# A change to a kernel

A Trainium2 kernel in Tile. Each change is traced through the code before it is run; then its result is given, and at the end why.

## The inputs

From the reference program:

~~~python
D_MODEL = 1024
BATCH = 1
SEQ = 256
DEPTH = 1
GRID_W = 64
CTX_LEN = 256
NH_M = 4
DQK_M = D_MODEL // 8
DV_M = D_MODEL // 4
MLSTM_CHUNK = 128
NH_D = 8
DH_D = D_MODEL // 16
Q_BLOCK = 128
ROPE_BASE = 10000.0
N_EXPERTS = 32
TOP_K = 4
D_FF = D_MODEL
SWIGLU_LIMIT = 7.0
SWIGLU_ALPHA = 1.702
EXPERT_BLOCK = 128
NORM_EPS = 1e-6
SPLIT_SIZES = (NH_M * DQK_M, NH_M * DQK_M, NH_M * DV_M, 4 * NH_M, NH_M * DV_M,
               NH_D * 2 * DH_D, NH_D * 2 * DH_D, NH_D * 2 * DH_D, D_MODEL, D_MODEL)
IN_COLS = sum(SPLIT_SIZES)
kernel_name = 'hybrid_mlstm_diffattn_moe_dit'
_drawn_inputs = setup_inputs
def setup_inputs(seed: int = 0) -> dict:
    key = jax.random.key(seed)
    ks = jax.random.split(key, 24)
    def nrm(k, shape, scale):
        return jax.random.normal(k, shape, jnp.float32) * scale
    L = DEPTH
    gate_base = jnp.array([0.0, 3.0, 0.0, 3.0], jnp.float32)[None, :, None]
    return {
        'x': nrm(ks[0], (BATCH, SEQ, D_MODEL), 1.0),
        'c': nrm(ks[1], (BATCH, D_MODEL), 1.0),
        'ctx': nrm(ks[2], (BATCH, CTX_LEN, D_MODEL), 1.0),
        'c_ctx': nrm(ks[3], (D_MODEL,), 1.0),
        'ada_w': nrm(ks[4], (L, D_MODEL, 6 * D_MODEL), 0.5 * D_MODEL ** -0.5),
        'ada_b': nrm(ks[5], (L, 6 * D_MODEL), 0.02),
        'norm1_g': 1.0 + nrm(ks[6], (L, D_MODEL), 0.02),
        'norm2_g': 1.0 + nrm(ks[7], (L, D_MODEL), 0.02),
        'w_in': nrm(ks[8], (L, D_MODEL, IN_COLS), D_MODEL ** -0.5),
        'mlstm_gate_b': (gate_base + nrm(ks[9], (L, 4, NH_M), 0.1)).reshape(L, 4 * NH_M),
        'mlstm_norm_g': 1.0 + nrm(ks[10], (L, NH_M, DV_M), 0.02),
        'diff_lambda': nrm(ks[11], (L, 4, DH_D), 0.1),
        'diff_norm_g': 1.0 + nrm(ks[12], (L, NH_D, 2 * DH_D), 0.02),
        'w_branch_a': nrm(ks[13], (L, NH_M * DV_M, D_MODEL), (NH_M * DV_M) ** -0.5),
        'w_branch_b': nrm(ks[14], (L, NH_D * 2 * DH_D, D_MODEL), (NH_D * 2 * DH_D) ** -0.5),
        'w_out': nrm(ks[15], (L, D_MODEL, D_MODEL), D_MODEL ** -0.5),
        'router_w': nrm(ks[16], (L, D_MODEL, N_EXPERTS), D_MODEL ** -0.5),
        'router_b': nrm(ks[17], (L, N_EXPERTS), 0.01),
        'exp_w1': nrm(ks[18], (L, N_EXPERTS, D_MODEL, 2 * D_FF), D_MODEL ** -0.5),
        'exp_b1': nrm(ks[19], (L, N_EXPERTS, 2 * D_FF), 0.01),
        'exp_w2': nrm(ks[20], (L, N_EXPERTS, D_FF, D_MODEL), D_FF ** -0.5),
        'exp_b2': nrm(ks[21], (L, N_EXPERTS, D_MODEL), 0.01),
        'final_norm_g': 1.0 + nrm(ks[22], (D_MODEL,), 0.02),
    }
def setup_inputs(seed=0):
    import zlib
    import numpy as np
    out = dict(_drawn_inputs(seed))
    spreads = {}
    factors = {'norm1_g': 4.405,
     'norm2_g': 2.976,
     'mlstm_norm_g': 8.0,
     'diff_lambda': 3.401,
     'diff_norm_g': 7.324,
     'router_b': 5.248,
     'exp_b1': 8.0,
     'exp_b2': 61.249,
     'final_norm_g': 8.2}
    for name, (base, spread) in spreads.items():
        noise = np.random.default_rng([zlib.crc32(name.encode()), seed]).standard_normal(out[name].shape)
        drawn = base * np.exp(spread * noise) if base else spread * noise
        out[name] = jnp.asarray(drawn.astype(out[name].dtype))
    for name, factor in factors.items():
        out[name] = (out[name] * factor).astype(out[name].dtype)
    return out
~~~

## The kernel

This version passes the check below. Parts that the changes do not touch are left out, as marked.

~~~python
from contextlib import ExitStack
import numpy as np
import concourse.bass as bass
import concourse.tile as tile
from concourse import mybir
from concourse.bass import ds
from concourse._compat import with_exitstack
F32 = mybir.dt.float32
F32R = mybir.dt.float32r
BF16 = mybir.dt.bfloat16
I32 = mybir.dt.int32
AF = mybir.ActivationFunctionType
OP = mybir.AluOpType
AX = mybir.AxisListType
PSUM = bass.MemoryType.PSUM
DRAM = bass.MemoryType.DRAM
D = 1024
KT = D // 128
T = 256
CTX = 256
E = 32
CAP = 64
EPS = 1e-6
LAM_INIT = 0.2
NEG = -1.0e30
R1, R2, LOOK = 4, 14, 2
PER_M, PER_D = 5, 5
FAR = 4096.0
ORDER = (1, 2, 3, 12, 0, 0, 0, 0, 5, 6, 10, 7, 4, 11, 8, 9, 13, 14)
C_MQ, C_MK, C_MV, C_G, C_O, C_DQ, C_DK, C_DV, C_P8, C_P9 = (
    0, 512, 1024, 2048, 2064, 3088, 4112, 5136, 6160, 7184)
K_ID, K_TRI, K_IOTA, K_FOLD = 0, 128, 256, 320
K_N = 352
F_MF, F_MB, F_COS, F_SIN = 0, 256, 512, 768
F_N = 1024
SWAP16 = [(i + 16) % 32 for i in range(32)]
def const_blocks():
# ... lines 38 to 52 left out
    for ch in range(128):
        ang = ((row if ch % 64 < 32 else col) * inv[ch % 16]).astype(np.float32)
        f[ch, F_COS:F_COS + 256] = np.cos(ang)
        f[ch, F_SIN:F_SIN + 256] = np.sin(ang) * (-1.0 if ch % 32 < 16 else 1.0)
    return c, f
class Work:
    def __init__(self):
        self.live = []
    def add(self, gen):
        self.live.append(gen)
        return gen
    def tick(self):
        for g in list(self.live):
            if next(g, self) is self:
                self.live.remove(g)
    def finish(self, name, named):
        while name not in named or named[name] in self.live:
            self.tick()
def pipe(units, period):
    units, live, t = list(units), [], 0
    while units or live:
        if units and t % period == 0:
            live.append(units.pop(0))
        for g in list(live):
            if next(g, pipe) is pipe:
                live.remove(g)
        t += 1
        yield
@with_exitstack
def hybrid_layer(ctx: ExitStack, tc, a, out, dbg=None):
    nc = tc.nc
    mm = nc.tensor.matmul
    tr = nc.tensor.transpose
    dve, act, pool = nc.vector, nc.scalar, nc.gpsimd
    ENG = mybir.EngineType
    ctx.enter_context(tc.manual_schedule())
    def dump(name, ap):
        if dbg and name in dbg:
            nc.gpsimd.dma_start(dbg[name], ap)
    def lanes(ap):
        return ap.bitcast(F32)
    def rsqrt(y, v, t):
        dve.tensor_scalar(y.bitcast(I32), v.bitcast(I32), -0.5, 1597463007.0, op0=OP.mult, op1=OP.add)
        dve.tensor_tensor(out=t, in0=y, in1=y, op=OP.mult)
        dve.tensor_tensor(out=t, in0=t, in1=v, op=OP.mult)
        dve.scalar_tensor_tensor(t, t, -10.0 / 3.0, t, op0=OP.add, op1=OP.mult)
        dve.scalar_tensor_tensor(y, t, 5.0, y, op0=OP.add, op1=OP.mult)
        dve.tensor_tensor(out=t, in0=y, in1=y, op=OP.mult)
        dve.scalar_tensor_tensor(t, t, -27.0 / 1024.0, v, op0=OP.mult, op1=OP.mult)
        dve.scalar_tensor_tensor(y, t, 0.5625, y, op0=OP.add, op1=OP.mult)
    def rstd_of(pool_, ssq, n, shape, name):
        v = pool_.tile(shape, F32, name=name + "v", bufs=1)
        y = pool_.tile(shape, F32, name=name + "y", bufs=1)
        t = pool_.tile(shape, F32, name=name + "t", bufs=1)
        dve.tensor_scalar(v, ssq, 1.0 / n, EPS, op0=OP.mult, op1=OP.add)
        rsqrt(y, v, t)
        return y
    def bcast(dst, src, off=0, n=D):
        nc.gpsimd.dma_start(dst, bass.AP(tensor=src.tensor, offset=src.offset + off, ap=[[0, 128], [1, n]]))
    keep = ctx.enter_context(tc.tile_pool(name="keep", bufs=1))
    ring = ctx.enter_context(tc.tile_pool(name="ring", bufs=R1))
    dram = ctx.enter_context(tc.tile_pool(name="dram", bufs=1, space=DRAM))
    def piece(src_ap, k, n, pool_=None, tile_=None):
        w = tile_ if tile_ is not None else (pool_ or ring).tile([128, 2048], F32, name="w", tag="w")
        v = w[:, 0:k * n].rearrange("p (k n) -> p k n", k=k)
        nc.sync.dma_start(v, src_ap)
        return v
    fr = ExitStack()
    early = ctx.enter_context(tc.tile_pool(name="early", bufs=1))
    four = fr.enter_context(tc.tile_pool(name="four", bufs=3))
    tmp2 = fr.enter_context(tc.tile_pool(name="tmp2", bufs=6))
    big = fr.enter_context(tc.tile_pool(name="big", bufs=9))
    stg = fr.enter_context(tc.tile_pool(name="stg", bufs=3))
    sm = fr.enter_context(tc.tile_pool(name="sm", bufs=1))
    upool = fr.enter_context(tc.tile_pool(name="upool", bufs=1))
    ps_acc = ctx.enter_context(tc.tile_pool(name="ps_acc", bufs=4, space=PSUM))
    ps_s = fr.enter_context(tc.tile_pool(name="ps_s", bufs=1, space=PSUM))
    ps_p = fr.enter_context(tc.tile_pool(name="ps_p", bufs=2, space=PSUM))
    def b8(shape, name, dtype=F32):
        return big.tile(shape, dtype, name=name, tag="b8")
    def f4(shape, name):
        return four.tile(shape, F32, name=name, tag="f4")
    def t2(shape, name):
        return tmp2.tile(shape, F32, name=name, tag="t2")
    def acc():
        return ps_acc.tile([128, 512], F32, name="acc", tag="acc")
    def pp():
        return ps_p.tile([128, 512], F32, name="pp", tag="pp")
    cst = keep.tile([128, K_N], F32, name="cst")
    x1 = keep.tile([128, 2, D], F32, name="x1")
    u2 = keep.tile([128, 2, D], F32, name="u2")
    gate = keep.tile([128, 2, E], F32, name="gate")
    sel = keep.tile([128, 2, E], BF16, name="sel")
    posm = keep.tile([128, 2, E], F32, name="posm")
    cnt = keep.tile([1, 1], I32, name="cnt")
    ones = keep.tile([128, 128], F32, name="ones")
    ident = cst[:, K_ID:K_ID + 128]
    fcst = early.tile([128, F_N], F32, name="fcst", tag="ea")
    cc = sm.tile([128, KT, 2], F32, name="cc")
    nc.sync.dma_start(cc, a["cT"])
    nc.sync.dma_start(cst, a["consts"])
    nc.sync.dma_start(x1, a["x"].rearrange("(m p) d -> p m d", p=128))
    xc = b8([128, 2, D], "xc")
    nc.sync.dma_start(xc, a["ctx"].rearrange("(m p) d -> p m d", p=128))
    small = {}
    def load_small(*names):
        for n in names:
            small[n] = sm.tile(list(a[n].shape), F32, name=n)
            nc.sync.dma_start(small[n], a[n])
    load_small("ng1T", "ada_bT")
    sil = sm.tile([128, KT, 32], F32, name="sil")
    pool.memset(sil, 0.0)
    pool.memset(ones, 1.0)
    trib = sm.tile([128, 128], BF16, name="trib")
    oneb = sm.tile([128, 128], BF16, name="oneb")
    B2T = sm.tile([128, KT], F32, name="B2T")
    th = sm.tile([128, KT, 2], F32, name="th")
    act.activation(th, cc, AF.Tanh, scale=0.5)
    dve.tensor_scalar(cc, cc, 0.5, None, op0=OP.mult)
    dve.scalar_tensor_tensor(sil[:, :, 0:2], th, 1.0, cc, op0=OP.add, op1=OP.mult)
    ssq = sm.tile([128, 4], F32, name="ssq1")
    xm = [xc[:, 0], xc[:, 1], x1[:, 0], x1[:, 1]]
    for m in (2, 3, 0, 1):
        j = f4([128, D], "junk")
        if m % 2 == 0:
            act.activation(j, xm[m], AF.Square, accum_out=ssq[:, m:m + 1])
        else:
            dve.scalar_tensor_tensor(j, xm[m], 1.0, xm[m], op0=OP.mult, op1=OP.mult, accum_out=ssq[:, m:m + 1])
    rs1 = rstd_of(sm, ssq, D, [128, 4], "rs1")
    dg = [t2([128, 128], "dg") for m in range(4)]
    for m in range(4):
        dve.tensor_scalar(dg[m], ident, rs1[:, m:m + 1], None, op0=OP.mult)
    S0 = ps_s.tile([128, 2, 512], F32, name="S", tag="S")
    A1 = sm.tile([128, 2, KT], F32, name="A1")
    B1 = sm.tile([128, 2, KT], F32, name="B1")
    ng1, abT = small["ng1T"], small["ada_bT"]
    pool.tensor_scalar(abT[:, 1], abT[:, 1], 1.0, None, op0=OP.add)
    quarters = [(j, h) for j in range(4) for h in range(2)]
    aw = {}
    def ada_load(n):
        for _ in range(n):
            if quarters:
                j, h = quarters.pop(0)
                w = ring.tile([128, 2048], F32, name="w", tag="w")
                v = w.rearrange("p (k s n) -> p k s n", k=4, s=2)
                for s in range(2):
                    nc.sync.dma_start(v[:, :, s], a["ada_w"][512 * h:512 * h + 512, 1024 * s + 256 * j:1024 * s + 256 * j + 256]
                                      .rearrange("(k p) n -> p k n", p=128))
                aw[j, h] = v
    def ada_first(j):
        q = slice(128 * j, 128 * j + 128)
        for h in range(2):
            for kk in range(4):
                k = 4 * h + kk
                for g in range(4):
                    mm(S0[32 * g:32 * g + 32, 0, q], sil[:, k, :], aw[j, h][:, kk, g // 2, 128 * (g % 2):128 * (g % 2) + 128],
                       start=(k == 0), stop=(k == KT - 1))
        mod = t2([128, 128], "mod0")
        act.copy(mod, S0[:, 0, q])
        tr(S0[:, 1, q], mod, ident)
        pv = S0[:, 1, q].rearrange("p (g b s) -> p s g b", g=2, b=2)
        c = slice(2 * j, 2 * j + 2)
        over = lambda v: v[:, None, c].to_broadcast([128, 2, 2])
        dve.tensor_tensor(out=A1[:, :, c], in0=pv[:, 0:2, 1], in1=over(abT[:, 1]), op=OP.add)
        dve.tensor_tensor(out=B1[:, :, c], in0=pv[:, 0:2, 0], in1=over(abT[:, 0]), op=OP.add)
        dve.tensor_tensor(out=A1[:, :, c], in0=A1[:, :, c], in1=over(ng1), op=OP.mult)
    uh = upool.tile([128, KT, 512], F32R, name="uh")
    ul = upool.tile([128, KT, 512], F32R, name="ul")
    us, xt = {}, {}
    def xpose(k):
        xt[k] = pp()
        for m in range(4):
            mm(xt[k][:, m * 128:(m + 1) * 128], xm[m][:, k * 128:(k + 1) * 128], dg[m], start=True, stop=True)
    def u_first(k):
        us[k] = t2([128, 512], "u")
        for m, s in ((0, slice(256, 512)), (1, slice(0, 256))):
            if k % 2 == 0:
                dve.tensor_scalar(us[k][:, s], xt[k][:, s], A1[:, m, k:k + 1], B1[:, m, k:k + 1],
                                  op0=OP.mult, op1=OP.add)
            else:
                act.activation(us[k][:, s], xt[k][:, s], AF.Identity, scale=A1[:, m, k:k + 1], bias=B1[:, m, k:k + 1])
    def u_second(k):
        act.copy(uh[:, k], us[k])
        dve.tensor_tensor(out=ul[:, k], in0=us[k], in1=lanes(uh[:, k]), op=OP.subtract)
    work = Work()
    mrow = dram.tile([8, 512], F32, name="mrow")
    def ada_rest():
        adab = f4([128, 2, 512], "adab")
        for b in range(2):
            nc.sync.dma_start(adab[:, b, :], bass.AP(tensor=a["ada_b"].tensor, offset=a["ada_b"].offset + 2048 * b + 2048,
                                                     ap=[[512, 4], [0, 32], [1, 512]]))
        for b in (1, 2):
            sums = b8([128, 4, 512], "sums")
            for k in range(KT):
                w = piece(a["ada_w"][k * 128:(k + 1) * 128, 2048 * b:2048 * b + 2048].rearrange("p (k n) -> p k n", k=4),
                          4, 512)
                yield
                for g in range(4):
                    if k == 0:
                        dve.tensor_scalar(sums[:, g], w[:, g], sil[:, k, 0:1], None, op0=OP.mult)
                    else:
                        dve.scalar_tensor_tensor(sums[:, g], w[:, g], sil[:, k, 0:1], sums[:, g], op0=OP.mult, op1=OP.add)
                    if g % 2:
                        yield
            ps = pp()
            for g in range(4):
                mm(ps[32 * g:32 * g + 32], ones[:, 0:32], sums[:, g], start=True, stop=True)
            m = t2([128, 512], "mod")
            dve.tensor_tensor(out=m, in0=ps, in1=adab[:, b - 1, :], op=OP.add)
            nc.gpsimd.dma_start(mrow[4 * b - 4:4 * b], m[0:128:32])
    Gc = sm.tile([128, 4, 64], F32, name="Gc")
    enm = sm.tile([128, 2, 64], F32, name="enm")
    gG = early.tile([64, 512], F32, name="gG", tag="eb")
    gN = early.tile([64, 512], F32, name="gN", tag="ec")
    nlam = sm.tile([128, 1], F32, name="nlam")
    def lam_work():
        lamr = t2([128, 256], "lamr")
        bcast(lamr, a["lam"], n=256)
        yield
        lp = t2([128, 64], "lp")
        le = sm.tile([128, 2], F32, name="le")
        for i in range(2):
            dve.scalar_tensor_tensor(lp, lamr[:, i * 128:i * 128 + 64], 1.0, lamr[:, i * 128 + 64:i * 128 + 128],
                                     op0=OP.mult, op1=OP.mult, accum_out=le[:, i:i + 1])
        act.activation(le, le, AF.Exp)
        dve.scalar_tensor_tensor(nlam, le[:, 1:2], -LAM_INIT, le[:, 0:1], op0=OP.add, op1=OP.subtract)
    def gates_work(pg):
        gf = t2([64, 512], "gf")
        gi = t2([64, 512], "gi")
        for dst, r in ((gf, 0), (gi, 64)):
            act.copy(dst[0:32], pg[r:r + 32])
            for h in range(2):
                dve.tensor_copy(dst[32:64, h * 256:h * 256 + 256], pg[r + 32:r + 64, h * 256:h * 256 + 256][:, ::-1])
        yield
        ge = t2([64, 512], "ge")
        dve.scalar_tensor_tensor(ge, gf, -1.0, gf, op0=OP.mult, op1=OP.min)
        act.activation(ge, ge, AF.Exp)
        yield
        dve.tensor_scalar(ge, ge, 1.0, None, op0=OP.add)
        act.activation(ge, ge, AF.Ln)
        yield
        dve.scalar_tensor_tensor(gf, gf, 0.0, ge, op0=OP.min, op1=OP.subtract)
        gF = t2([64, 512], "gF")
        dve.tensor_tensor_scan(gF, gf, gf, 0.0, op0=OP.add, op1=OP.min)
        yield
        pool.tensor_tensor(out=gi, in0=gi, in1=gF, op=OP.subtract)
        yield
        gM = t2([64, 512], "gM")
        dve.tensor_tensor_scan(gM, gi, gi, 0.0, op0=OP.max, op1=OP.max)
        yield
        pool.tensor_tensor(out=gF[:, 256:512], in0=gF[:, 256:512], in1=gM[:, 256:512], op=OP.add)
        for r, rv in ((slice(0, 32), 1), (slice(32, 64), -1)):
            for h in range(2):
                pool.tensor_copy(gG[r, h * 256:h * 256 + 256], gi[r, h * 256:h * 256 + 256][:, ::rv])
            pool.tensor_scalar(gN[r, 0:256], gM[r, 256:512][:, ::rv], -1.0, None, op0=OP.mult)
            pool.tensor_copy(gN[r, 256:512], gF[r, 256:512][:, ::rv])
            yield
        for _ in range(4):
            yield
        pt = pp()
        for b in range(4):
            tr(pt[:, b * 64:b * 64 + 64], gG[:, b * 128:b * 128 + 128], ident[0:64, 0:64])
        for b in range(2):
            tr(pt[:, 256 + b * 64:256 + b * 64 + 64], gN[:, 256 + b * 128:256 + b * 128 + 128], ident[0:64, 0:64])
        dve.tensor_copy(Gc, pt[:, 0:256].rearrange("p (b r) -> p b r", b=4))
        act.activation(enm, pt[:, 256:384].rearrange("p (b r) -> p b r", b=2), AF.Exp, scale=-1.0)
    St = {}
    hm_ = []
    dd = sm.tile([128, 2, 8], F32, name="dd")
    def mlstm_unit(h, d):
        if not hm_:
            hm_.append(b8([128, 2, 4, 256], "hm"))
        hm = hm_[0]
        if d == 0:
            St[h] = ps_s.tile([128, 4, 256], F32, name="S", tag="S")
            for b in range(4):
                mm(St[h][:, b], mk[:, h, b * 128:b * 128 + 128], mq[:, h], start=True, stop=True)
        S = St[h]
        r = 32 * d + h
        pn = pp()
        mm(pn[:, 0:256], ident[0:64, r:r + 1].to_broadcast([64, 128]), gN[:, 0:256], start=True, stop=True)
        yield
        dgm = t2([128, 256], "dgm")
        fm = F_MB if d else F_MF
        dve.tensor_tensor(out=dgm, in0=pn[:, 0:256], in1=fcst[:, fm:fm + 256], op=OP.add)
        Dm = f4([128, 4, 256], "Dm")
        act.activation(Dm[:, 0], pn[:, 0:256], AF.Exp, bias=Gc[:, 0, r:r + 1])
        act.activation(Dm[:, 1], pn[:, 0:256], AF.Exp, bias=Gc[:, 1, r:r + 1])
        if d == 0:
            act.activation(Dm[:, 2, 128:256], pn[:, 128:256], AF.Exp, bias=Gc[:, 2, r:r + 1])
        else:
            act.activation(Dm[:, 3, 0:128], pn[:, 0:128], AF.Exp, bias=Gc[:, 3, r:r + 1])
        act.activation(Dm[:, 2, 0:128], dgm[:, 0:128], AF.Exp, bias=Gc[:, 2, r:r + 1])
# ... lines 346 to 349 left out
        Sf = S.rearrange("p b t -> p (b t)")
        for lo, hi in (((0, 768), (896, 1024)) if d == 0 else ((0, 640), (768, 1024))):
            dve.tensor_tensor(out=Df[:, lo:hi], in0=Df[:, lo:hi], in1=Sf[:, lo:hi], op=OP.mult)
        yield
        for tt in range(2):
# ... lines 355 to 368 left out
            if d == 0:
                act.activation(hm[:, tt, h], po[:, 0:256], AF.Copy, scale=dc)
            else:
                dve.scalar_tensor_tensor(hm[:, tt, h], po[:, 0:256], dc, hm[:, tt, h], op0=OP.mult, op1=OP.add)
                j = t2([128, 256], "junk2")
                act.activation(j, hm[:, tt, h], AF.Square, accum_out=ssm[:, tt, h:h + 1])
    ssm = sm.tile([128, 2, 4], F32, name="ssm")
    def to_chan(src, gcol, vh, vl, ks):
        for k in ks:
            p = pp()
            for tt in range(2):
                tr(p[:, tt * 128:tt * 128 + 128], src(tt, k), ident)
            act.activation(vh[:, k], p[:, 0:256], AF.Copy, scale=gcol[:, k:k + 1])
            dve.scalar_tensor_tensor(vl[:, k], p[:, 0:256], gcol[:, k:k + 1], lanes(vh[:, k]),
                                     op0=OP.mult, op1=OP.subtract)
            yield
    br = {}
    def mlstm_post():
# ... lines 387 to 395 left out
        br["al"] = b8([128, KT, 256], "al", F32R)
        yield from to_chan(lambda tt, k: hm[:, tt, k // 2, (k % 2) * 128:(k % 2) * 128 + 128], mng5,
                           br["ah"], br["al"], range(KT))
    od_ = []
    sso = sm.tile([128, 2, 8], F32, name="sso")
    def diff_unit(c, h, tt):
        if not od_:
            od_.append(b8([128, 2, 8, 128], "od"))
        od = od_[0]
        dq, dk, dv = dqs[c], dks[c], dvs[c]
        S = ps_s.tile([128, 2, 512], F32, name="S", tag="S")
        for m in range(2):
            mm(S[:, m], dq[64 * m:64 * m + 64, h, tt * 128:tt * 128 + 128], dk[64 * m:64 * m + 64, h],
               start=True, stop=True)
        yield
        mx = sm.tile([128, 8], F32, name="mx", bufs=2)
        dve.tensor_reduce(out=mx[:, 0:2], in_=S, op=OP.max, axis=AX.X)
        dve.tensor_scalar(mx[:, 0:2], mx[:, 0:2], -0.125, None, op0=OP.mult)
        P = [t2([128, 512], "P") for _ in range(2)]
        for m in (1, 0):
            act.activation(P[m], S[:, m], AF.Exp, scale=0.125, bias=mx[:, m:m + 1], accum_out=mx[:, 2 + m:3 + m])
        yield
        yield
        dve.reciprocal(mx[:, 5:6], mx[:, 3:4])
        dve.tensor_tensor(out=mx[:, 5:6], in0=mx[:, 5:6], in1=nlam, op=OP.mult)
        dve.tensor_scalar(P[1], P[1], mx[:, 5:6], None, op0=OP.mult)
        dve.reciprocal(mx[:, 4:5], mx[:, 2:3])
        dve.scalar_tensor_tensor(P[0], P[0], mx[:, 4:5], P[1], op0=OP.mult, op1=OP.add)
        yield
        yield
        yield
        pa = pp()
        for b in range(4):
            tr(pa[:, b * 128:b * 128 + 128], P[0][:, b * 128:b * 128 + 128], ident)
        aT = t2([128, 512], "aT")
        act.copy(aT, pa)
        yield
        yield
        po = pp()
        for b in range(4):
            mm(po[:, 0:128], aT[:, b * 128:b * 128 + 128], dv[:, b, h * 128:h * 128 + 128],
               start=(b == 0), stop=(b == 3))
        yield
        hh = 4 * c + h
        dve.tensor_copy(od[:, tt, hh], po[:, 0:128])
        j = t2([128, 128], "junk3")
        act.activation(j, po[:, 0:128], AF.Square, accum_out=sso[:, tt, hh:hh + 1])
    def diff_post(c):
        od = od_[0]
        rso = rstd_of(sm, sso[:, :, 4 * c:4 * c + 4], 128, [128, 2, 4], "rso%d" % c)
        yield
        dve.tensor_tensor(out=od[:, :, 4 * c:4 * c + 4], in0=od[:, :, 4 * c:4 * c + 4],
                          in1=rso[:, :, :, None].to_broadcast([128, 2, 4, 128]), op=OP.mult)
        yield
        if c == 0:
            br["bh"] = b8([128, KT, 256], "bh", F32R)
            br["bl"] = b8([128, KT, 256], "bl", F32R)
        yield from to_chan(lambda tt, k: od[:, tt, k], dng8, br["bh"], br["bl"], range(4 * c, 4 * c + 4))
    ALLT, LAT = (0, 512), (256, 512)
    w_in = a["w_in"]
    class Chunk:
        def __init__(self, src, c0, kind, toks, evac, u=None, done=None, before=None, width=512, tail=None,
                     later=None, place=None):
            self.place = place
            self.ws = {}
            self.src, self.c0, self.kind, self.toks, self.evac = src, c0, kind, toks, evac
            self.u = u or (lambda: (uh, ul))
            self.done, self.before, self.width, self.tail, self.later = done, before, width, tail, later
            self.st = {}
            self.n = (toks[1] - toks[0]) // 128 if kind == "tok" else width // 128
            self.half = kind == "chan" and toks[1] - toks[0] == 256
            self.ticks = 1 if width < 512 else self.n * (2 if toks[1] - toks[0] == 512 and kind == "chan" else
                                                         2 if kind == "tok" else 1) // 4
        def load(self, i):
            self.ws[i] = piece(self.src[i * 512:i * 512 + 512, self.c0:self.c0 + 512]
                               .rearrange("(k p) n -> p k n", p=128), 4, 512,
                               tile_=self.place(i) if self.place else None)
        def split(self, k):
            n = self.width
            if n < 512:
                if k == 0:
                    self.w = piece(self.src, KT, n)
                raw = self.w[:, k]
            else:
                if k % 4 == 0 and k // 4 not in self.ws:
                    self.load(k // 4)
                raw = self.ws[k // 4][:, k % 4]
            wh = stg.tile([128, 512], F32R, name="wh")
            wl = stg.tile([128, 512], F32R, name="wl")
            act.copy(wh[:, 0:n], raw)
            dve.tensor_tensor(out=wl[:, 0:n], in0=raw, in1=lanes(wh[:, 0:n]), op=OP.subtract)
            self.st[k] = wh, wl
        def step(self, k):
            if k == 0:
                self.ps = [acc() for _ in range(self.n // 2 if self.half else self.n)]
            vh, vl = self.u()
            wh, wl = self.st.pop(k)
            st, sp = k == 0, k == KT - 1 and self.tail is None
            t0, t1 = self.toks
            for j in range(self.n):
                if self.kind == "tok":
                    s = slice(t0 + j * 128, t0 + j * 128 + 128)
                    mm(self.ps[j], vh[:, k, s], wh, start=st, stop=False)
                    mm(self.ps[j], vh[:, k, s], wl, start=False, stop=False)
                    mm(self.ps[j], vl[:, k, s], wh, start=False, stop=sp)
                else:
                    c = slice(j * 128, j * 128 + 128)
                    if self.half:
                        o, f, g = self.ps[j // 2][:, j % 2 * 256:j % 2 * 256 + 256], st and j % 2 == 0, True
                    else:
                        o, f, g = self.ps[j], st, False
                    mm(o, wh[:, c], vh[:, k, t0:t1], start=f, stop=False, skip_group_check=g)
                    mm(o, wh[:, c], vl[:, k, t0:t1], start=False, stop=False, skip_group_check=g)
                    mm(o, wl[:, c], vh[:, k, t0:t1], start=False, stop=sp, skip_group_check=g)
            if k == KT - 1:
                if self.tail:
                    self.tail(self.ps)
                for j, p in enumerate(self.ps):
                    self.evac(j, p)
                if self.later:
                    work.add(self.later(self.ps))
                if self.done:
                    self.done()
    chunks = []
    def add(*args, **kw):
        chunks.append(Chunk(*args, **kw))
    named = {}
    def start(name, gen):
        named[name] = work.add(gen)
    def need(*names):
        def f():
            for n in names:
                work.finish(n, named)
        return f
    def two(t, k):
        return t[:, k:k + 2].rearrange("p k t -> p (k t)")
    mk = b8([128, 4, 512], "mk")
    mng5 = sm.tile([128, KT], F32, name="mng5")
    dng8 = sm.tile([128, KT], F32, name="dng8")
    def start_a():
        load_small("gate_b", "mngT", "dngT", "rw", "rb")
        nc.sync.dma_start(fcst, a["fconsts"])
        pool.tensor_copy(trib, cst[:, K_TRI:K_TRI + 128])
        pool.memset(oneb, 1.0)
        pool.tensor_scalar(mng5, small["mngT"], 0.5, None, op0=OP.mult)
        pool.tensor_scalar(dng8, small["dngT"], 1.0 - LAM_INIT, None, op0=OP.mult)
        start("ada", ada_rest())
        start("lam", lam_work())
    add(w_in, C_MK, "chan", ALLT, lambda j, p: act.copy(mk[:, j], p), done=start_a,
        place=lambda i: b8([128, 2048], "wk"))
    add(a["w_g"], 0, "chan", ALLT, lambda j, p: start("gates", gates_work(p)), width=128,
        tail=lambda ps: mm(ps[0], small["gate_b"], ones[0:1, 0:1].to_broadcast([1, 512]), start=False, stop=True))
    mv = []
    for c in range(2):
        v = b8([128, 4, 2, 258], "mv")
        mv.append(v)
        pool.memset(v[:, :, :, 256:257], 1.0)
        pool.memset(v[:, :, :, 257:258], 0.0)
        def ev_v(j, p, v=v):
            (act.copy if j % 2 else dve.tensor_copy)(v[:, j, :, 0:256], p.rearrange("p (h d) -> p h d", h=2))
        add(w_in, C_MV + 512 * c, "tok", ALLT, ev_v)
    mq = f4([128, 4, 256], "mq")
    def attention():
        yield from pipe([mlstm_unit(h, d) for h in range(4) for d in range(2)], PER_M)
        while og is None:
            yield
        start("mp", mlstm_post())
        for c in range(2):
            while c not in dvs:
                yield
            yield from pipe([diff_unit(c, h, tt) for h in range(4) for tt in range(2)], PER_D)
            start("dp%d" % c, diff_post(c))
    def start_m():
        need("ada", "gates")()
        start("attn", attention())
    add(w_in, C_MQ, "chan", LAT, lambda j, p: act.mul(two(mq, 2 * j), p, 128 ** -0.5), done=start_m)
    cosb = fcst[:, F_COS:F_COS + 256]
    sinb = fcst[:, F_SIN:F_SIN + 256]
    dks, dqs, dvs = {}, {}, {}
    def rope(x):
        n = x.shape[1]
        t = t2([128, n, 256], "rt")
        cb, sb = (v[:, None, :].to_broadcast([128, n, 256]) for v in (cosb, sinb))
        for i in range(n):
            dve.stream_shuffle(t[:, i], x[:, i], SWAP16)
        pool.tensor_tensor(out=x, in0=x, in1=cb, op=OP.mult)
        dve.tensor_tensor(out=t, in0=t, in1=sb, op=OP.mult)
        pool.tensor_tensor(out=x, in0=x, in1=t, op=OP.add)
    def rope_work(x):
        for i in range(2):
            yield
            rope(x[:, 2 * i:2 * i + 2])
    def diff_chunks(c):
        def ev_k(j, p):
            if j == 0:
                dks[c] = b8([128, 4, 512], "dk")
            (act.copy if j % 2 else dve.tensor_copy)(dks[c][:, j], p)
        add(w_in, C_DK + 512 * c, "chan", ALLT, ev_k, later=lambda ps: rope_work(dks[c][:, :, 256:512]))
        def ev_q(j, p):
            if j == 0:
                dqs[c] = f4([128, 4, 256], "dq")
            act.copy(two(dqs[c], 2 * j), p)
        add(w_in, C_DQ + 512 * c, "chan", LAT, ev_q, later=lambda ps: rope_work(dqs[c]))
        def ev_v(j, p):
            if j == 0:
                dvs[c] = b8([128, 4, 512], "dv")
            (act.copy if j % 2 else dve.tensor_copy)(dvs[c][:, j], p)
        add(w_in, C_DV + 512 * c, "tok", ALLT, ev_v)
    diff_chunks(0)
    og_ = []
    for c in range(2):
        def ev_g(j, p, c=c):
            if not og_:
                og_.append(b8([128, 2, D], "og"))
            s = slice(c * 512, c * 512 + 512)
            act.activation(og_[0][:, j, s], p, AF.Tanh, scale=0.5)
            pool.tensor_scalar(og_[0][:, j, s], og_[0][:, j, s], 1.0, None, op0=OP.add)
        def start_p():
            nonlocal og
            og = og_[0]
        add(w_in, C_O + 512 * c, "tok", LAT, ev_g, done=start_p if c else None)
    og = None
    diff_chunks(1)
    t8, t9 = [], []
    for t, c0 in ((t8, C_P8), (t9, C_P9)):
        for c in range(2):
            def ev_t(j, p, t=t, c=c):
                if not t:
                    t.append(b8([128, KT, 256], "tg"))
                act.activation(two(t[0], 4 * c + 2 * j), p, AF.Tanh, scale=0.5)
            add(w_in, c0 + 512 * c, "chan", LAT, ev_t)
    for c in range(2):
        def ev_a(j, p, c=c):
            t = two(t8[0], 4 * c + 2 * j)
            dve.scalar_tensor_tensor(t, t, 1.0, p, op0=OP.add, op1=OP.mult)
        add(a["w_a"], 512 * c, "chan", (0, 256), ev_a, u=lambda: (br["ah"], br["al"]),
            before=None if c else (lambda: load_rows()))
    b1_ = []
    def before_b():
        b1_.append(early.tile([128, 512], F32, name="b1s", tag="eb"))
        nc.sync.dma_start(b1_[0], a["b1"])
        router_const()
        for i in range(2):
            chunks[-1].load(i)
    for c in range(2):
        def ev_b(j, p, c=c):
            k = 4 * c + 2 * j
            if k == 0:
                br["yh"] = b8([128, KT, 256], "yh", F32R)
                br["yl"] = b8([128, KT, 256], "yl", F32R)
            t = two(t9[0], k)
            dve.scalar_tensor_tensor(t, t, 1.0, p, op0=OP.add, op1=OP.mult)
        def late_b(ps, c=c):
            for j in range(2):
                k = 4 * c + 2 * j
                t, yh = two(t8[0], k), two(br["yh"], k)
                pool.tensor_tensor(out=t, in0=t, in1=two(t9[0], k), op=OP.add)
                act.copy(yh, t)
                dve.tensor_tensor(out=two(br["yl"], k), in0=t, in1=lanes(yh), op=OP.subtract)
                yield
            if c:
                for i in range(2):
                    yield from scaled_columns(chunks[-1].ws[i])
        add(a["w_b"], 512 * c, "chan", (0, 256), ev_b, u=lambda: (br["bh"], br["bl"]),
            before=need("attn", "dp0", "dp1") if c == 0 else before_b, later=late_b)
    rows_ = []
    def router_const():
        p = pp()
        for k in range(KT):
            mm(p[:, 0:E], B2T[:, k:k + 1].to_broadcast([128, 128]), small["rw"][:, k], start=(k == 0), stop=False)
        mm(p[:, 0:E], ones[0:1, 0:128], small["rb"], start=False, stop=True)
        act.copy(Rc, p[:, 0:E])
    def load_rows():
        rows = upool.tile([128, 4, D], F32, name="rows", tag="uh")
        rows_.append(rows)
        for i in range(3):
            bcast(rows[:, i], mrow, i * D)
        bcast(rows[:, 3], a["ng2"])
        nc.gpsimd.dma_start(B2T, bass.AP(tensor=mrow.tensor, offset=mrow.offset + D, ap=[[1, 128], [128, KT]]))
        pool.tensor_scalar(rows[:, 0], rows[:, 0], 0.5, None, op0=OP.mult)
        pool.tensor_scalar(rows[:, 2], rows[:, 2], 1.0, None, op0=OP.add)
        pool.tensor_tensor(out=rows[:, 2], in0=rows[:, 2], in1=rows[:, 3], op=OP.mult)
    wo_ = []
    def place_o(c, i):
        if c:
            return b8([128, 2048], "wo")
        if not wo_:
            wo_.append(upool.tile([128, 2, 2048], F32, name="wo", tag="ul"))
        return wo_[0][:, i]
    ss2 = sm.tile([128, 4], F32, name="ss2")
    Rc = sm.tile([128, E], F32, name="Rc")
    def biased(bias):
        G = [acc() for _ in range(2)]
        for f in range(4):
            mm(G[f // 2][64 * (f % 2):64 * (f % 2) + 64], *bias(f), start=True, stop=False)
        return G
    def bias_of(e):
        return biased(lambda f: (ident[:, f * E + e:f * E + e + 1].to_broadcast([128, CAP]), b1_[0]))
    rs2_ = []
    u2T_, plg_ = [], []
    def router_turn(c, tt):
        if not u2T_:
            u2T_.append(upool.tile([128, 2, KT, 128], F32, name="u2T", tag="ul"))
            plg_.append([pp(), pp()])
        u2T = u2T_[0]
        p = acc()
        for k in range(4):
            tr(p[:, k * 128:k * 128 + 128], u2[:, tt, c * 512 + k * 128:c * 512 + k * 128 + 128], ident)
        act.copy(u2T[:, tt, 4 * c:4 * c + 4].rearrange("p k t -> p (k t)"), p)
    def router_part(c, tt):
        for k in range(4 * c, 4 * c + 4):
            mm(plg_[0][tt][:, 0:E], u2T_[0][:, tt, k], small["rw"][:, k], start=(k == 0), stop=(k == KT - 1))
    def scaled_columns(v):
        for k in range(4):
            yield
            pool.tensor_tensor(out=v[:, k], in0=v[:, k], in1=rows_[0][:, 0, 512:1024], op=OP.mult)
    for c in range(2):
        def late_o(ps, c=c):
            s = slice(c * 512, c * 512 + 512)
            rows = rows_[0]
            for j in range(2):
                if c == 0:
                    dve.tensor_tensor(out=ps[j], in0=ps[j], in1=rows[:, 0, s], op=OP.mult)
                    dve.tensor_tensor(out=x1[:, j, s], in0=x1[:, j, s], in1=ps[j], op=OP.add)
                else:
                    dve.tensor_tensor(out=x1[:, j, s], in0=x1[:, j, s], in1=ps[j], op=OP.add)
                if c == 0:
                    yield
# ... lines 724 to 726 left out
            for j in range(2):
                act.activation(ps[j], x1[:, j, s], AF.Square, accum_out=ss2[:, 2 * c + j:2 * c + j + 1])
            if c == 1:
                sst = sm.tile([128, 2], F32, name="sst")
# ... lines 731 to 738 left out
            for j in range(2):
                router_part(c, j)
        add(a["w_o"], 512 * c, "tok", (0, 256), lambda j, p: None, u=lambda: (br["yh"], br["yl"]),
            later=late_o, place=lambda i, c=c: place_o(c, i))
    steps = [(ch, k) for ch in chunks for k in range(KT)]
    first = chunks[0]
# ... lines 745 to 765 left out
    for i, (ch, k) in enumerate(steps):
        if i < KT - 2:
            continue
        while ahead <= min(i + LOOK, len(steps) - 1):
            steps[ahead][0].split(steps[ahead][1])
            ahead += 1
        if k == 0 and ch.before:
            ch.before()
        ch.step(k)
        for _ in range(ch.ticks):
# ... lines 776 to 782 left out
    def u2_dve(tt, hf):
        s = slice(hf * 512, hf * 512 + 512)
        dve.scalar_tensor_tensor(u2[:, tt, s], u2[:, tt, s], rs2[:, tt:tt + 1], rows[:, 1, s], op0=OP.mult, op1=OP.add)
    def u2_act(tt, hf):
        s = slice(hf * 512, hf * 512 + 512)
        act.activation(u2[:, tt, s], u2[:, tt, s], AF.Copy, scale=rs2[:, tt:tt + 1])
        pool.tensor_tensor(out=u2[:, tt, s], in0=u2[:, tt, s], in1=rows[:, 1, s], op=OP.add)
# ... lines 790 to 792 left out
    lgp = sm.tile([128, 2, E], F32, name="lgp")
# ... lines 794 to 796 left out
    def onehots(P, pcols, n):
        dve.tensor_tensor(out=P, in0=iota[:, None, None, :].to_broadcast([128, 2, n, CAP]),
                          in1=pcols[:, :, :, None].to_broadcast([128, 2, n, CAP]), op=OP.is_equal)
    P0 = keep.tile([128, 2, 2, CAP], F32, name="P0")
    top = sm.tile([128, 2, 8], F32, name="top")
    gt = sm.tile([128, 2, E], F32, name="gt")
    eq = sm.tile([128, 2, E], F32, name="eq")
    ngt = sm.tile([128, 2, 4], F32, name="ngt")
    ce = sm.tile([128, 2, E], F32, name="ce")
# ... lines 806 to 815 left out
    off = sm.tile([128, 2, E], F32, name="off", tag="ce")
# ... lines 817 to 829 left out
    def gates_of():
# ... lines 831 to 838 left out
        cmx = sm.tile([1, 8], F32, name="cmx")
# ... lines 840 to 844 left out
    tp = lambda name, bufs, **kw: ctx.enter_context(tc.tile_pool(name=name, bufs=bufs, reuse_waits="tile", **kw))
# ... lines 846 to 850 left out
    def epiece(src, k, n):
        i = nth[0] % (R1 + R2)
        nth[0] += 1
        return piece(src, k, n, tile_=slot(i))
    def slot(i):
        if ORDER[i] == 0:
            return ring.tile([128, 2048], F32, name="w", tag="w")
        return slot2(ORDER[i])
    def slot2(i):
        return ring2[i - 1].tile([128, 2048 + 16 * (3 < i < 13)], F32, name="v%d_" % i)[:, 0:2048]
    bank1 = lambda n, bufs=1: ps_m.tile([128, 512], F32, name=n, tag=n, bufs=bufs)
    g2r = early.tile([128, D], F32, name="g2r", tag="ea")
    nc.sync.dma_start(g2r, bass.AP(tensor=mrow.tensor, offset=mrow.offset + 3 * D, ap=[[0, 128], [1, D]]))
    b2s = mo.tile([E, D], F32, name="b2s", tag="b2")
    nc.gpsimd.dma_start(b2s, a["b2"])
    gT = early.tile([E, 256], F32, name="gT", tag="ec")
    def gather(P, n):
        XG = mt.tile([128, KT, n * CAP], F32, name="XG", tag="XG")
        for hf in range(2):
            p = bank1("pga", 2).rearrange("p (k s) -> p k s", k=4)
            for kk in range(4):
                k = hf * 4 + kk
                for tt in range(2):
                    mm(p[:, kk, 0:n * CAP], u2[:, tt, k * 128:k * 128 + 128],
                       P[:, tt].rearrange("p e s -> p (e s)"), start=(tt == 0), stop=(tt == 1))
            (act.copy if hf else dve.tensor_copy)(XG[:, hf * 4:hf * 4 + 4], p[:, :, 0:n * CAP])
        return XG
    def gated(P, gcols, n):
        PG = mt.tile([128, 2, n + 1, CAP], F32, name="PG", tag="PG")
        dve.tensor_tensor(out=PG[:, :, 0:n], in0=P, in1=gcols[:, :, :, None].to_broadcast([128, 2, n, CAP]),
                          op=OP.mult)
        pool.tensor_copy(PG[:, :, n], PG[:, :, 0])
        return PG
    def transposed(PG, n):
        PGT = mt.tile([128, 4, 128], F32, name="PGT", tag="PGT", bufs=2)
        p4 = bank1("ptr")
        for i in range(4):
            s = i // 2 if n == 2 else 0
            tr(p4[:, i * 128:i * 128 + 128], PG[:, i % 2, s:s + 2].rearrange("p e s -> p (e s)"), ident)
        act.copy(PGT.rearrange("p i t -> p (i t)"), p4)
        return PGT
    def expert(XG, sw, G, w1p, w2p, between):
# ... lines 893 to 897 left out
        g = mt.tile([128, 512], F32, name="eg")
        s = mt.tile([128, 512], F32, name="es")
        l = mt.tile([128, 512], F32, name="el")
# ... lines 901 to 909 left out
        aT_ = mt.tile([128, 4, 128], F32, name="eaT")
        act.copy(aT_.rearrange("p j s -> p (j s)"), pt_)
        Y = bank1("py")
# ... lines 913 to 920 left out
    def evac_y(Y2, Y, sw):
        for dh in range(2):
            r = slice(64 * (dh ^ sw), 64 * (dh ^ sw) + 64)
            dve.tensor_tensor(out=Y2[r, dh], in0=Y[r], in1=g2r[r, dh * 512:dh * 512 + 512], op=OP.mult)
    def scatter(PGT, Y2, parts):
        for dh in range(2):
            for tt in range(2):
                p = acc()
                mm(p, PGT[parts[dh], 2 * dh + tt, :], Y2[parts[dh], dh], start=True, stop=True)
                s = slice(dh * 512, dh * 512 + 512)
                dve.tensor_tensor(out=x1[:, tt, s], in0=x1[:, tt, s], in1=p, op=OP.add)
    def pair_in(pr):
        P = mt.tile([128, 2, 2, CAP], F32, name="P", tag="P")
        onehots(P, posm[:, :, 2 * pr:2 * pr + 2], 2)
        return P, gated(P, gate[:, :, 2 * pr:2 * pr + 2], 2)
    XG = gather(P0, 2)
    PG = gated(P0, gate[:, :, 0:2], 2)
    def out_bias():
# ... lines 939 to 942 left out
        for dh in range(2):
            s = slice(dh * 512, dh * 512 + 512)
            for tt in range(2):
                p = acc()
                mm(p, gT[:, tt * 128:tt * 128 + 128], b2s[:, s], start=True, stop=True)
                t = mt.tile([128, 512], F32, name="es")
# ... lines 949 to 952 left out
    for pr in range(E // 2):
        nxt = {}
        Y2 = mt.tile([128, 2, 512], F32, name="Y2")
        for sw in range(2):
            e = 2 * pr + sw
            w2c = {}
            def w1p(k):
                return epiece(a["w1"][e, k * 128:(k + 1) * 128, :].rearrange("p (k n) -> p k n", k=1), 1, 2048)[:, 0]
            def w2p(kf):
                if kf % 2 == 0:
                    w2c[0] = epiece(a["w2"][e, kf * 128:kf * 128 + 256, :].rearrange("(k p) n -> p k n", p=128),
                                    2, 1024)
                return w2c[0][:, kf % 2]
            def between():
                if sw == 0:
                    if pend:
                        scatter(*pend)
                    else:
                        out_bias()
                    if pr == 0:
# ... lines 973 to 978 left out
            Y = expert(XG, sw, G0 if e == 0 else bias_of(e), w1p, w2p, between)
            evac_y(Y2, Y, sw)
        pend = nxt["PGT0"] if pr == 0 else PGT, Y2, full
        if pr == 1:
            fng = mo.tile([128, D], F32, name="fng", tag="b2")
            nc.sync.dma_start(fng, bass.AP(tensor=a["fng"].tensor, offset=a["fng"].offset, ap=[[0, 128], [1, D]]))
        if "XG" in nxt:
            XG, PGT = nxt["XG"], nxt["PGT"]
    scatter(*pend)
    most = nc.values_load(cnt[0:1, 0:1], min_val=0, max_val=T)
    with tc.If(most > CAP):
        scr = dram.tile([E, 2, 128, 2], F32, name="scr")
# ... lines 991 to 993 left out
        with tc.For_i(0, E, 1) as e:
            pg2 = mt.tile([128, 2, 2], F32, name="pg2")
# ... lines 996 to 998 left out
            for r in range(1, T // CAP):
                dve.tensor_scalar(pg2[:, 0], pg2[:, 0], -float(CAP), None, op0=OP.add)
                P = mt.tile([128, 2, 1, CAP], F32, name="P", tag="P")
                onehots(P, pg2[:, 0, :, None], 1)
                XG = gather(P, 1)
                PGT = transposed(gated(P, pg2[:, 1, :, None], 1), 1)
                w2c = {}
                def w1p(k):
                    return piece(a["w1"][ds(e, 1), k * 128:(k + 1) * 128, :].rearrange("o p n -> p o n"),
                                 1, 2048, tile_=slot2(2 + k % 8))[:, 0]
                def w2p(kf):
                    if kf % 2 == 0:
                        w2c[0] = piece(a["w2"][ds(e, 1), kf * 128:kf * 128 + 256, :]
                                       .rearrange("o (k p) n -> p (o k) n", p=128), 2, 1024,
                                       tile_=slot2(10 + kf // 2))
                    return w2c[0][:, kf % 2]
                Y = expert(XG, 0, biased(lambda f: (ones[0:1, 0:CAP], b1e[:, f])), w1p, w2p, lambda: None)
                Y2 = mt.tile([128, 2, 512], F32, name="Y2")
                evac_y(Y2, Y, 0)
                scatter(PGT, Y2, (slice(0, 64), slice(64, 128)))
    ssf = mt.tile([128, 4], F32, name="ssf")
    for dh in range(2):
        for tt in range(2):
            s = slice(dh * 512, dh * 512 + 512)
            j = mt.tile([128, 512], F32, name="es")
            act.activation(j, x1[:, tt, s], AF.Square, accum_out=ssf[:, 2 * dh + tt:2 * dh + tt + 1])
            pool.tensor_tensor(out=x1[:, tt, s], in0=x1[:, tt, s], in1=fng[:, s], op=OP.mult)
    sft = mt.tile([128, 2], F32, name="sft")
    dve.tensor_tensor(out=sft, in0=ssf[:, 0:2], in1=ssf[:, 2:4], op=OP.add)
    rsf = rstd_of(mt, sft, D, [128, 2], "rsf")
    for tt in range(2):
        dve.tensor_scalar(x1[:, tt], x1[:, tt], rsf[:, tt:tt + 1], None, op0=OP.mult)
        nc.sync.dma_start(out[tt * 128:(tt + 1) * 128, :], x1[:, tt])
def layout(i):
    f = lambda v: np.ascontiguousarray(np.asarray(v, dtype=np.float32))
    kt = lambda v: f(np.asarray(v).reshape(KT, 128).T)
    r = {}
    r["x"] = f(i["x"]).reshape(T, D)
# ... lines 1037 to 1039 left out
    r["ada_w"] = f(i["ada_w"]).reshape(D, 6 * D)
    r["ada_b"] = f(i["ada_b"]).reshape(6 * D)
    r["ada_bT"] = f(f(i["ada_b"]).reshape(48, 128)[0:16].T).reshape(128, 2, KT)
    r["ng1T"] = kt(i["norm1_g"])
    r["ng2"] = f(i["norm2_g"]).reshape(D)
# ... lines 1045 to 1068 left out
def kernel(**inputs):
# ... lines 1070 to 1073 left out
    for name, v in layout(inputs).items():
        arrays["in_%s_dram" % name] = v
        args[name] = nc.dram_tensor("in_%s_dram" % name, v.shape, F32, kind="ExternalInput").ap()
    out = nc.dram_tensor("out_0_dram", (T, D), F32, kind="ExternalOutput").ap()
# ... lines 1078 to 1082 left out
~~~

## The check

Each version is built for the chip and then run in the instruction-level simulator with its race detector on. The run must end, and the outputs must be finite and agree with the reference within bounds. A version can fail by a data race, a semaphore race, a deadlock, NaN or inf, wrong values, a read of memory that it has not written, or a refusal by the build. The simulator fills memory that was never written with NaN and refuses most reads of bytes that still belong to an earlier tile. Tile gives a tile its slot at its first write; tiles of one tag take their slots in the order in which the code first writes them, while other ready work may be reordered; a deadlock over slots is found when the kernel is built.

## Change 1, to the kernel above

~~~diff
--- before.py
+++ after.py
@@ -252,8 +252,7 @@
                         dve.tensor_scalar(sums[:, g], w[:, g], sil[:, k, 0:1], None, op0=OP.mult)
                     else:
                         dve.scalar_tensor_tensor(sums[:, g], w[:, g], sil[:, k, 0:1], sums[:, g], op0=OP.mult, op1=OP.add)
-                    if g % 2:
-                        yield
+                    yield
             ps = pp()
             for g in range(4):
                 mm(ps[32 * g:32 * g + 32], ones[:, 0:32], sums[:, g], start=True, stop=True)
@@ -566,7 +565,7 @@
             yield from pipe([diff_unit(c, h, tt) for h in range(4) for tt in range(2)], PER_D)
             start("dp%d" % c, diff_post(c))
     def start_m():
-        need("ada", "gates")()
+        need("gates")()
         start("attn", attention())
     add(w_in, C_MQ, "chan", LAT, lambda j, p: act.mul(two(mq, 2 * j), p, 128 ** -0.5), done=start_m)
     cosb = fcst[:, F_COS:F_COS + 256]
@@ -629,7 +628,7 @@
             t = two(t8[0], 4 * c + 2 * j)
             dve.scalar_tensor_tensor(t, t, 1.0, p, op0=OP.add, op1=OP.mult)
         add(a["w_a"], 512 * c, "chan", (0, 256), ev_a, u=lambda: (br["ah"], br["al"]),
-            before=None if c else (lambda: load_rows()))
+            before=None if c else (lambda: (need("ada")(), load_rows())))
     b1_ = []
     def before_b():
         b1_.append(early.tile([128, 512], F32, name="b1s", tag="eb"))
~~~

### Trace

1. Hunk 1: `ada_rest` yields after every `g`, so 5 yields per k instead of 3; it touches `sums` (tag b8), `adab` (f4), `w` ring pieces, `pp` and `mod` (t2).
Hunk 2: `start_m` no longer finishes "ada" before starting `attention`.
Hunk 3: "ada" is finished before `load_rows` at the first w_a chunk.

2. Is `mrow` still written before it is read? `need("ada")` precedes `load_rows`, whose `bcast(rows[:, i], mrow, i * D)` is the first reader. The tuple evaluates left to right, and Tile orders the DRAM tile's write before its read. B2T and g2r read later still. This place closes.

3. How long does `ada_rest` live? Before: 2·8·3 = 48 yields, ended by call 49. After: 2·8·5 = 80 yields. Call 41 emits the b=1 sum, and call 81 emits `dve.tensor_tensor(out=m, in0=ps, in1=adab[:, b - 1, :]...)` for b=2, the last read of `adab`.

4. Ticks per step from `self.ticks`: mk 2, w_g 1, each mv chunk 2, mq 1, dk 2, dq 1. The body of `for _ in range(ch.ticks)` is left out; it is taken as one tick per trip. `start_a` runs in step k=7 of mk. Ticks follow: 2 (mk), 8 (w_g) → 10, 32 (mv) → 42, 7 (mq k=0..6) → 49, then `start_m`. The old 48 yields fit exactly in 49 calls, which supports the count. Gates has 12 or so yields within 40 ticks, so `need("gates")` adds none.

5. Attention gets its first call at tick 50, so pipe time t = tick − 50. Unit j starts at t = 5j and writes `Dm` one call later: unit 0 at tick 51, unit 4 at 71, unit 5 at 76. The dk chunk covers ticks 51 to 66, dq k=0..6 covers 67 to 73. Then `dqs[c] = f4(...)` is written by `act.copy(two(dqs[c], 2 * j), p)`, after tick 73 and before 74.

6. Tag f4 has `bufs=3`. Who holds it there?
- `adab`: filled at tick 1, last read at tick 81.
- `mq`: written at the mq evacuation; last read by `mm(St[h][:, b], mk..., mq[:, h]...)` for h=3, d=0, unit 6, t=30, tick 80.
- `Dm` of unit 4 (tick 71): one slot, read in its own unit.
- `dq` of c=0: requested after tick 73, read by diff units only after all eight mLSTM units.
In the old version `adab` was gone, leaving `mq`, `dq` and one rotating slot for `Dm`.

7. Can `dq` get a slot? Unit 4's Dm can release one once its reads finish, and dq then takes it. First writes of one tag follow code order, so dq comes before unit 5's Dm. The three slots are now adab, mq, dq. Unit 5's `Dm[:, 0]` activation at tick 76 needs one of them.

8. Could `mq` be released first? Its last read fills `St[3]`, tag "S" in `ps_s` with `bufs=1`. That slot still holds `St[2]`, which unit 5 (h=2, d=1) reads in `in0=Df[:, lo:hi], in1=Sf[:, lo:hi]`, after its Dm is written. So mq waits on Dm 5.

9. Could `adab` be released first, with ready work reordered? Its last reader needs `ps = pp()` from call 81. Tag pp is first written in code order, and unit 5's own `po` precedes it. The lines allocating po are left out, but unit 6's `pn = pp()` at tick 80 is printed and also precedes call 81; the pn `mm` comes after `St[3]` in the TensorE stream. Similarly, `mod` in tag t2 follows unit 5's first `junk2`. On VectorE, a strict FIFO, the adab read is emitted behind unit 5's Df multiply. In emission order, that route also waits on Dm 5.

10. Could `dq` be released first? Its last readers are `diff_unit` matmuls, started only when the mLSTM pipe ends, so they come after unit 5 and unit 6. No. All three holders wait on Dm 5, and Dm 5 waits for a holder.

11. Is b8 also short? Around tick 73: mk, two mv, sums, hm, dk make 6, and dv makes 7 of 9. That closes. The ring order between ada pieces and chunk pieces shifts only; each piece's readers are emitted soon after its load. Growth in SBUF is none.

12. Weighing: memory contents and the order of mrow hold. The longer life of `adab` puts four simultaneous demands on three f4 slots, from the dq evacuation on, with a closed wait cycle through S and pp. It does not depend on timing in the simulator. The forecast is a slot deadlock, found when the kernel is built.

Verdict before the run: it deadlocks (chance of passing: 4 in 100).

### Result

The version deadlocked.

~~~text
DeadlockException: Deadlock detected!
Tile dq_1662 (needed by I-1663, InstTensorCopy from kernel.py::596) is waiting for a slot of tag 'f4' of pool 'four' (bufs=3); all of that tag's slots are held by Dm_1602, adab_601, mq_177.
Tile w_1889 (needed by I-1890, InstDMACopy from kernel.py::118) is waiting for a slot of tag 'w' (without tag= or offset=, a tile's tag is its name) of pool 'ring' (bufs=4); all of that tag's slots are held by w_1592, w_1625, w_1708, w_1748.
Tile acc_1676 (needed by I-1684, InstMatmult from kernel.py::497) is waiting for a slot of tag 'acc' (without tag= or offset=, a tile's tag is its name) of pool 'ps_acc' (bufs=4); all of that tag's slots are held by acc_1478, acc_1479, acc_1674, acc_1675.
If the tiles on a line above must be live at the same time, raise bufs= for their tag or give some of them another tag.
  line 1077, in kernel: with tile.TileContext(nc) as tc:
~~~

## Trying a fix

Steps 6 to 10 found it: `dq_1662` waits for an `f4` slot held by `Dm_1602`, `adab_601` and `mq_177`, with `bufs=3`. Hunks 1 and 2 keep `adab` into attention. A repair must take this bias out of `f4`; `m` can receive it and be added in place.

~~~diff
--- before.py
+++ after.py
@@ -238,8 +238,4 @@
     mrow = dram.tile([8, 512], F32, name="mrow")
     def ada_rest():
-        adab = f4([128, 2, 512], "adab")
-        for b in range(2):
-            nc.sync.dma_start(adab[:, b, :], bass.AP(tensor=a["ada_b"].tensor, offset=a["ada_b"].offset + 2048 * b + 2048,
-                                                     ap=[[512, 4], [0, 32], [1, 512]]))
         for b in (1, 2):
             sums = b8([128, 4, 512], "sums")
@@ -254,9 +250,12 @@
                         dve.scalar_tensor_tensor(sums[:, g], w[:, g], sil[:, k, 0:1], sums[:, g], op0=OP.mult, op1=OP.add)
                     yield
+            m = t2([128, 512], "mod")
+            nc.sync.dma_start(m, bass.AP(tensor=a["ada_b"].tensor, offset=a["ada_b"].offset + 2048 * b,
+                                         ap=[[512, 4], [0, 32], [1, 512]]))
+            yield
             ps = pp()
             for g in range(4):
                 mm(ps[32 * g:32 * g + 32], ones[:, 0:32], sums[:, g], start=True, stop=True)
-            m = t2([128, 512], "mod")
-            dve.tensor_tensor(out=m, in0=ps, in1=adab[:, b - 1, :], op=OP.add)
+            dve.tensor_tensor(out=m, in0=ps, in1=m, op=OP.add)
             nc.gpsimd.dma_start(mrow[4 * b - 4:4 * b], m[0:128:32])
     Gc = sm.tile([128, 4, 64], F32, name="Gc")
~~~

With `adab` gone, `mq`, `dq` and one rotating `Dm` fit the three `f4` slots. `m` keeps its 2 KiB `t2` slot one tick longer, and no space is added. The new yield moves the second sum to call 83, past the tick where unit 6's `pn` waits for its reader in one of two `pp` slots. Left-out `po` lines could still fill both; likely they do not, so a pass is expected. Chance of passing: 82 in 100.

The patched version passed the check.

The run confirms that moving the bias out of `f4` into `m` clears the deadlock; the patched version was not run on a chip. It is a cure, and all three hunks stay. It gives up the early load of the bias. "Steps 6 to 10 found it" is too wide: step 6 did, while steps 7 and 10 close a cycle that the message contradicts. "A repair must take this bias out of `f4`" is too strict: the message also offers a larger `bufs=`, which was not tried. The extra yield rests on a guess at left-out `po` lines, and no run tested it alone.

## Why change 1 failed

Slots go at first write, and four tiles cannot be live in three slots; the check's text and the message give this rule. Before the change, finishing "ada" before attention freed `adab`.

The rest of the cycle is likely this. The `Dm` named among the holders is probably unit 4's, whose last readers come after a yield. The `dv` matmuls are emitted ahead of them on TensorE, and I-1684 waits for acc_1676. The four 'acc' slots are held by acc_1478 and acc_1479, apparently the `dq` sums that the waiting copy must evacuate, and by acc_1674 and acc_1675, the first `dv` accumulators. So the copy waits for the `Dm`, the `Dm` for TensorE, and TensorE for the copy. Once the bias is out of the tag, the copy finds its slot and the cycle cannot start.

On a chip. The build stops while the instructions are being ordered, so no program exists and nothing reaches a chip.

The trace in hindsight. Step 6 decided it: a longer-lived `adab` beside `mq`, `dq` and a `Dm` in three f4 slots. The cycle drawn from it was wrong. Step 7, "Unit 4's Dm can release one": the message shows `dq` itself waiting, with a `Dm` still held. Step 10, "All three holders wait on Dm 5": `dq` holds nothing, and the `Dm` that holds a slot is likely unit 4's. Step 12, "a closed wait cycle through S and pp": the message lists 'acc', f4 and the ring, and neither S nor pp. The counts 49, 81 and tick 73 recount correctly, given step 4's guess that the left-out loop body makes one tick per trip. The body of `for tt in range(2)` is left out, so the last readers of that `Dm`, and the unit that owns it, are inferred.

To carry over. When a change spreads a generator over more ticks and drops the wait that ended it, list the tiles of its tag live at each later first write, and for the waiting writer check whether the matmuls queued ahead of the holder's last reader need an accumulator that this same writer must evacuate.
